# Two mixer layers (SSD, attention, gated delta) with feed-forward blocks

A Trainium2 kernel in Tile, and a series of changes to it. Each change is traced through the code, then its result is given.

Weight pieces are loaded by DMA into `raw` tiles and split into float32r `hi` and `lo` parts on ScalarE and on VectorE or GpSimd. `passes` then multiplies each piece in three matmuls per k step, accumulating in one of eight PSUM banks, and an `evac` function moves the result on. The mixers run as Python generators on a side list; `pump` steps them between groups of matmuls, so their instructions interleave with the weight tasks. Activations live in 77 slots of tag `m`, and the framework derives the semaphores from the reads and writes of each tile. In `ssd_group`, a matmul of `segL` and `segR` forms differences of cumulative sums, a second matmul adds the causal mask, and `Exp` times `CB` gives `M`.

## The inputs

The reference program's inputs, by name, type and shape:

~~~text
x: float32 [1, 512, 1024]
ffn1_pre_g: float32 [1, 1024]
ffn1_w_gate: float32 [1, 1024, 2816]
ffn1_w_up: float32 [1, 1024, 2816]
ffn1_w_down: float32 [1, 2816, 1024]
ffn1_post_g: float32 [1, 1024]
mix_pre_g: float32 [1, 1024]
w_in: float32 [1, 1024, 10272]
gate_b: float32 [1, 2048]
ssd_conv_w: float32 [1, 4, 3072]
ssd_conv_b: float32 [1, 3072]
ssd_dt_bias: float32 [1, 32]
ssd_A_log: float32 [1, 32]
ssd_D: float32 [1, 32]
ssd_norm_g: float32 [1, 2048]
ssd_w_branch: float32 [1, 2048, 1024]
da_lambda_q1: float32 [1, 64]
da_lambda_k1: float32 [1, 64]
da_lambda_q2: float32 [1, 64]
da_lambda_k2: float32 [1, 64]
da_subln_g: float32 [1, 128]
da_w_branch: float32 [1, 1024, 1024]
w_out: float32 [1, 1024, 1024]
mix_post_g: float32 [1, 1024]
ffn2_pre_g: float32 [1, 1024]
ffn2_w_gate: float32 [1, 1024, 2816]
ffn2_w_up: float32 [1, 1024, 2816]
ffn2_w_down: float32 [1, 2816, 1024]
ffn2_post_g: float32 [1, 1024]
norm1_g_2: float32 [1, 1024]
w_in_2: float32 [1, 1024, 8280]
gdn_conv_w_2: float32 [1, 4, 3072]
gdn_a_log_2: float32 [1, 8]
gdn_dt_bias_2: float32 [1, 8]
gdn_norm_g_2: float32 [1, 128]
idx_k_norm_g_2: float32 [1, 64]
branch_gate_b_2: float32 [1, 2048]
w_out_2: float32 [1, 1024, 1024]
norm2_g_2: float32 [1, 1024]
ffn_w_up_2: float32 [1, 1024, 5632]
ffn_conv_w_2: float32 [1, 3, 5632]
ffn_conv_b_2: float32 [1, 5632]
ffn_w_down_2: float32 [1, 2816, 1024]
final_g_2: float32 [1024]
~~~

## The kernel

This version passes the check below. Parts that the changes do not touch are left out, as marked.

~~~python
import math
from collections import deque
from contextlib import ExitStack
import numpy as np
import concourse.bass as bass
import concourse.tile as tile
from concourse import mybir
from concourse._compat import with_exitstack
from concourse.masks import make_identity
F32 = mybir.dt.float32
FR = mybir.dt.float32r
BF = mybir.dt.bfloat16
AF = mybir.ActivationFunctionType
OP = mybir.AluOpType
P = 128
T = 512
D = 1024
KD = 8
NF = 22
EPS = 1e-6
VEC = [("ffn1_pre_g", 8), ("ffn1_post_g", 8), ("mix_pre_g", 8), ("mix_post_g", 8),
       ("ffn2_pre_g", 8), ("ffn2_post_g", 8), ("norm1_g_2", 8), ("norm2_g_2", 8), ("final_g_2", 8),
       ("ssd_norm_g", 16), ("da_subln_g", 1), ("gdn_norm_g_2", 1), ("ffn_conv_w_2", 132), ("ffn_conv_b_2", 44)]
HALF = [("ssd_conv_w", 96), ("ssd_conv_b", 24), ("gate_b", 16), ("gdn_conv_w_2", 96), ("branch_gate_b_2", 16)]
ROW = [("ssd_dt_bias", 32), ("ssd_A_log", 32), ("ssd_D", 32), ("da_lambda_q1", 64), ("da_lambda_k1", 64),
       ("da_lambda_q2", 64), ("da_lambda_k2", 64), ("gdn_a_log_2", 8), ("gdn_dt_bias_2", 8), ("idx_k_norm_g_2", 64)]
VOFF, ROFF = {}, {}
# ... lines 28 to 35 left out
NV = _o
# ... lines 37 to 40 left out
NR = _o
BIG = 1e30
BUD1, BUD2 = 1, 4
YA = 1
YB = (1, 1)
YC = (1, 1)
YD = (1, 1)
YE = 3
Y1, Y2 = 2, 2
Y3, Y4 = 3, 5
YG = 4, 2, 1
YP = 1, 3, 2, 2
R1, R2, RS, NS = 5, 9, 3, 3
ALL, HA, HB = slice(0, T), slice(0, T // 2), slice(T // 2, T)
WAIT = "wait"
class Piece:
    def __init__(self, src, k0, nk, cols):
        self.src, self.k0, self.nk, self.cols = src, k0, nk, cols
        self.hi = self.lo = self.raw = None
class Task:
    tm = False
    def __init__(self, pieces, x, evac):
        self.pieces, self.x, self.evac = pieces, x, evac
class TokTask:
    tm = True
    def __init__(self, pieces, x, evac):
        self.pieces, self.x, self.evac = pieces, x, evac
class Stream:
    def __init__(self, gen, rate):
        self.gen, self.rate, self.credit, self.done, self.blocked, self.free = gen, rate, 0.0, False, False, False
    def step(self):
        if not self.done:
            try:
                n = next(self.gen)
                self.blocked = n is WAIT
                if n and not self.blocked:
                    self.credit -= n - 1
            except StopIteration:
                self.done = True
class Kern:
    RAW, SPL, SA = 3, 4, 2
    RATE_SSD, RATE_ATT = 1.0, 0.8
    RATE_PRE, RATE_GRP, RATE_DSA, RATE_IDX = 1.0, 1.0, 1.0, 1.0
    def __init__(self, ctx, tc, ap, out, stop=None):
        self.tc, self.nc, self.ap, self.out, self.stop = tc, tc.nc, ap, out, stop
        self.cp = ctx.enter_context(tc.tile_pool(name="const", bufs=1))
        self.wp = ctx.enter_context(tc.tile_pool(name="w", bufs=1))
        self.mp = ctx.enter_context(tc.tile_pool(name="m", bufs=77))
        self.sp = ctx.enter_context(tc.tile_pool(name="small", bufs=24))
        self.dp = ctx.enter_context(tc.tile_pool(name="dr", bufs=1, space=bass.MemoryType.DRAM))
        self.dseg = self.dp.tile([2, P, P], F32, name="dseg")
        self.dA = self.dp.tile([64, 2 * T], F32, name="dA")
        self.dT = self.dp.tile([P, 2 * T], F32, name="dT")
        self.dgdn = self.dp.tile([2, 64, P], F32, name="dgdn")
        self.dh = [self.dp.tile([P, T], F32, name=f"dh{k}") for k in range(KD)]
        self.pp = ctx.enter_context(tc.tile_pool(name="ps", bufs=8, space=bass.MemoryType.PSUM))
        ctx.enter_context(tc.manual_schedule())
        self.n = 0
        self.queue = []
        self.nload = self.nsplit = 0
        self.side = deque()
        self.lo_eng = "v"
        self.budget, self.BUDGET = 0, BUD1
    def nm(self, s):
        self.n += 1
        return f"{s}{self.n}"
    def m(self, name="m", dt=F32, shape=(P, T)):
        return self.mp.tile(list(shape), dt, name=self.nm(name), tag="m")
    def small(self, w, name="sm", dt=F32, tag="sm", bufs=None):
        return self.sp.tile([P, w], dt, name=self.nm(name), tag=tag, bufs=bufs)
    def psd(self):
        return self.pp.tile([P, T], F32, name=self.nm("pd"), tag="b")
    def pss(self):
        return self.pp.tile([P, T], F32, name=self.nm("pq"), tag="b")
    def load(self, j):
        p = self.queue[j]
        n = p.nk * p.cols
        p.raw = self.wp.tile([P, 1024], F32, name=self.nm("wr"), tag="raw", bufs=self.RAW)
        self.nc.sync.dma_start(p.raw[:, :n], p.src)
    def split(self, j):
        while self.nload < min(j + self.RAW - 1, len(self.queue)):
            self.load(self.nload)
            self.nload += 1
        nc, p = self.nc, self.queue[j]
        n = p.nk * p.cols
        p.hi = self.wp.tile([P, 1024], FR, name=self.nm("wh"), tag="hi", bufs=self.SPL)
        p.lo = self.wp.tile([P, 1024], FR, name=self.nm("wl"), tag="lo", bufs=self.SPL)
        nc.scalar.activation(p.hi[:, :n], p.raw[:, :n], AF.Copy)
        eng = nc.vector if self.lo_eng == "v" else nc.gpsimd
        eng.tensor_tensor(p.lo[:, :n], p.raw[:, :n], p.hi[:, :n].bitcast(F32), op=OP.subtract)
        p.raw = None
    def ahead(self, j):
        while self.nsplit < min(j + 1, len(self.queue)):
            self.split(self.nsplit)
            self.nsplit += 1
    def passes(self, ps, piece, kk, x, first, last, cs=ALL):
        nc = self.nc
        xh, xl = (t[:, cs] for t in x(piece.k0 + kk))
        ps = ps[:, cs]
        c = piece.cols
        hi, lo = piece.hi[:, kk * c:(kk + 1) * c], piece.lo[:, kk * c:(kk + 1) * c]
        nc.tensor.matmul(ps, hi, xh, start=first, stop=False)
        nc.tensor.matmul(ps, hi, xl, start=False, stop=False)
        nc.tensor.matmul(ps, lo, xh, start=False, stop=last)
    def run_batch(self, tb, nxt, hooks, steps=((ALL, None),)):
        pcs = [t.pieces[0] for t in tb]
        for t in tb:
            assert len(t.pieces) == 1 and t.pieces[0].nk == KD
        self.ahead(self.pos + len(tb) - 1)
        pss = [self.psd() for _ in tb]
        for cs, step in steps:
            kb = KD if cs is HA else 5
            for k in range(KD):
                if step:
                    step(k)
                if k < kb:
                    for t, pc, ps in zip(tb, pcs, pss):
                        self.passes(ps, pc, k, t.x, k == 0, k == KD - 1, cs)
            for t, pc, ps in zip(tb, pcs, pss):
                for k in range(kb, KD):
                    self.passes(ps, pc, k, t.x, False, k == KD - 1, cs)
        self.pos += len(tb)
        self.ahead(self.pos + 1)
# ... lines 164 to 172 left out
    def boundary(self, tasks, rows, steps, nxt):
# ... lines 174 to 177 left out
        for cs in (HA, HB):
            for u, (t, pc) in enumerate(units):
# ... lines 180 to 196 left out
                if end:
                    t.evac(ps, cs)
        if not rows:
            return
        st = {}
# ... lines 202 to 211 left out
        def step_b(k):
            steps(k + 2, HB, st["b"])
        return (HA, step_a), (HB, step_b)
    def run_task(self, t):
# ... lines 216 to 218 left out
        for pi, pc in enumerate(t.pieces):
            assert self.queue[self.pos] is pc
            self.ahead(self.pos + self.SA)
            for kk in range(pc.nk):
                last = kk == pc.nk - 1
                self.passes(ps, pc, kk, t.x, pi == 0 and kk == 0, pi == len(t.pieces) - 1 and last)
                if kk % 3 == 2 and not last:
                    self.pump()
            self.pos += 1
            if pi < len(t.pieces) - 1:
                self.pump()
        self.evac(t, ps)
        self.pump()
    def run_tok(self, t):
        nc = self.nc
# ... lines 234 to 252 left out
    def run(self, seq):
        for t in seq:
            if callable(t):
                t()
            else:
                self.run_task(t)
    def evac(self, t, *a):
        r = t.evac(*a)
        if r is not None:
            s = self.start(r)
            s.free = True
            s.step()
    def start(self, gen, rate=1.0):
        s = Stream(gen, rate)
        self.side.append(s)
        return s
    def after(self, *keys):
        for k in keys:
            while k in self.streams and not self.streams[k].done:
                yield WAIT
    def finish(self, s):
        while not s.done:
            s.step()
            if s.blocked and not s.done:
                for o in list(self.side):
                    if o is not s:
                        o.step()
    def pump(self):
        self.budget = min(self.budget + self.BUDGET, self.BUDGET + 1)
        for s in list(self.side):
            s.credit = min(s.credit + s.rate, 1 + s.rate)
            if s.credit >= 1 and not s.done and (s.free or self.budget >= 1):
                s.credit -= 1
                s.step()
                if not s.free and not s.blocked:
                    self.budget -= 1
            if s.done:
                self.side.remove(s)
    def plan(self, seq):
        for t in seq:
            if not callable(t):
                self.queue += t.pieces
# ... lines 295 to 307 left out
    def rows2(self, r, cs=ALL):
        rb = self.pss()
        for i in range(cs.start // P, cs.stop // P):
            self.nc.tensor.transpose(rb[:, i * P:(i + 1) * P], r[:, i:i + 1].to_broadcast([P, P]), self.ident)
        return rb
    def warm(self, func):
        w = self.small(1)
        self.nc.scalar.activation(w, self.ones[:, 0:1], func)
    def vec(self, name, i):
        o = VOFF[name] + i
        return self.pv[:, o:o + 1]
    def make_x(self, k, gname, x, cs=ALL):
# ... lines 320 to 325 left out
        nc.vector.scalar_tensor_tensor(xl, h, self.vec(gname, k), xh.bitcast(F32), op0=OP.mult, op1=OP.subtract)
    def acc_sq(self, st, src, first, cs=ALL, last=False):
        nc = self.nc
        if first and st["acc"] is None:
# ... lines 330 to 335 left out
    def pre_rows1(self):
        self.pre_r = self.rows1(self.pre_acc["acc"], D, False)
    def pre_rows2(self):
        rb = self.rows2(self.pre_r)
        self.rb = self.m("rb")
        self.nc.scalar.activation(self.rb, rb, AF.Copy)
        self.rhalf = self.sp.tile([P, 4], F32, name=self.nm("rh"), tag="rh", bufs=2)
        self.nc.vector.tensor_scalar(self.rhalf, self.pre_r, 0.5, None, op0=OP.mult)
    def post_steps(self, y, post_g, next_g):
# ... lines 345 to 347 left out
        def post(k, cs, rb):
            v = y[k][:, cs]
            nc.vector.scalar_tensor_tensor(v, v, self.vec(post_g, k), rb[:, cs], op0=OP.mult, op1=OP.mult)
        def add(k, cs):
            h = self.h[k][:, cs]
            nc.vector.tensor_tensor(h, h, y[k][:, cs], op=OP.add)
        def nxt(k, cs):
            self.make_x(k, next_g, x, cs)
            self.acc_sq(st, self.h[k][:, cs], k == 0, cs)
# ... lines 357 to 368 left out
        return step
    def wtile(self, name, g, nk, cols=P, k0=0):
        a = self.ap[name]
        return Piece(a[g, :, k0 * cols:(k0 + nk) * cols], k0, nk, cols)
    def ffn_tasks(self, wg, wu, wd):
        A = {}
        st = {}
        nc = self.nc
        def ev_gate(f):
            def ev(ps):
                t = self.m("g")
                nc.vector.tensor_tensor(t, ps, self.rb, op=OP.mult)
                nc.scalar.activation(t, t, AF.Silu)
                st["g"] = t
            return ev
# ... lines 384 to 399 left out
        return up, self.down_tasks(wd, A), A
    def down_tasks(self, wd, A, parts=((0, 8), (8, 7), (15, 7))):
        y = [None] * KD
        st = {"acc": None}
        nc = self.nc
        def ev_down(f):
            def ev(ps, cs=ALL):
                last = cs is not ALL
                if y[f] is None:
                    y[f] = self.m("y")
                if last:
                    self.acc_sq(st, ps[:, cs], f == 0, cs, last)
                    nc.scalar.activation(y[f][:, cs], ps[:, cs], AF.Copy)
                else:
                    nc.vector.tensor_copy(y[f], ps)
                    self.acc_sq(st, ps, f == 0)
                if f == 4:
                    self.warm(AF.Sqrt)
            return ev
        down = []
        for f in range(KD):
            down.append(Task([self.wtile(wd, f, n, k0=k0) for k0, n in parts], lambda k: A[k], ev_down(f)))
        down[0].y, down[0].st = y, st
        return down
    def transposes(self, dst, srcs):
        for i, a in enumerate(srcs):
            n = a.shape[0]
            self.nc.tensor.transpose(dst[:, i * P:i * P + n], a, self.ident[0:n, 0:n])
    def conv_silu(self, ps, name, nch, f, bias):
# ... lines 429 to 432 left out
        w = [self.vec(name, j * nch + f) for j in range(4)]
        if bias is not None:
            nc.scalar.activation(a, x, AF.Identity, scale=w[3], bias=bias)
        else:
            nc.scalar.activation(a, x, AF.Copy, scale=w[3])
        yield
        for j in (2, 1, 0):
# ... lines 440 to 445 left out
        return a
    def split_to(self, src, g):
        nc = self.nc
        hi = self.m("sh", FR)
        nc.scalar.activation(hi, src, AF.Copy, scale=g)
        lo = self.m("sl", FR)
        nc.vector.scalar_tensor_tensor(lo, src, g, hi.bitcast(F32), op0=OP.mult, op1=OP.subtract)
        return hi, lo
    def stack_split(self, x, eng):
        nc = self.nc
        u, v = self.m("su", FR), self.m("sv", FR)
        lo, hi = slice(0, 64), slice(64, P)
        nc.scalar.activation(u[lo], x[lo], AF.Copy)
        nc.scalar.activation(v[hi], x[hi], AF.Copy)
        yield
        eng.tensor_tensor(u[hi], x[lo], u[lo].bitcast(F32), op=OP.subtract)
        eng.tensor_tensor(v[lo], x[hi], v[hi].bitcast(F32), op=OP.subtract)
        return u, v
    def stack_dup(self, x, eng):
        nc = self.nc
        u, v, r = self.m("du", FR), self.m("dv", FR), self.m("dr", FR)
        lo, hi = slice(0, 64), slice(64, P)
        nc.scalar.activation(u[lo], x[lo], AF.Copy)
        nc.scalar.activation(v[hi], x[hi], AF.Copy)
        yield
        nc.scalar.activation(u[hi], x[lo], AF.Copy)
        nc.scalar.activation(v[lo], x[hi], AF.Copy)
        eng.tensor_tensor(r[lo], x[lo], u[lo].bitcast(F32), op=OP.subtract)
        eng.tensor_tensor(r[hi], x[hi], v[hi].bitcast(F32), op=OP.subtract)
        return u, v, r
    def stack_mm(self, ps, q, k, m, qs, w):
        r = slice(64 * m, 64 * m + 64)
        self.nc.tensor.matmul(ps[:, :w], q[m][:, qs], k[m][:, :w], start=True, stop=False)
        self.nc.tensor.matmul(ps[:, :w], q[m][r, qs], k[2][r, :w], start=False, stop=True)
    def softplus(self, v, w, out, mid):
        nc = self.nc
        a, e, s, d = (mid(w) for _ in range(4))
        nc.scalar.activation(a, v, AF.Abs)
        nc.scalar.activation(e, a, AF.Exp, scale=-1.0)
        nc.vector.tensor_scalar(s, e, 1.0, None, op0=OP.add)
        nc.scalar.activation(a, s, AF.Ln)
        nc.vector.scalar_tensor_tensor(d, s, -1.0, e, op0=OP.add, op1=OP.subtract)
        nc.vector.reciprocal(s, s)
        nc.vector.tensor_tensor(d, d, s, op=OP.mult)
        nc.vector.tensor_tensor(a, a, d, op=OP.subtract)
        nc.vector.scalar_tensor_tensor(out, v, 0.0, a, op0=OP.max, op1=OP.add)
    def keep(self, w, name, dt=F32):
        return self.sp.tile([P, w], dt, name=self.nm(name), tag=name, bufs=1)
    def mids(self):
        cur = {}
        def mid(w, dt=F32):
            t, n = cur.get(dt, (None, 4))
            if n == 4:
                t, n = self.m("mid", dt), 0
            cur[dt] = t, n + 1
            return t[:, n * P:n * P + w]
        return mid
    def row(self, name):
        o, n = ROFF[name]
        return self.pr[:, o:o + n]
    def ssd_consts(self):
        nc, cp = self.nc, self.cp
        t = self.m("ssdc")
        self.tri, self.allones = t[:, 0:P], t[:, P:2 * P]
        nc.gpsimd.memset(self.tri, 1.0)
        nc.gpsimd.affine_select(self.tri, self.tri, pattern=[[1, P]], compare_op=OP.is_ge, fill=0.0, base=0,
                                channel_multiplier=-1)
        nc.gpsimd.memset(self.allones, 1.0)
        self.identb = cp.tile([P, P], BF, name="identb")
        nc.vector.tensor_copy(self.identb, self.ident)
        self.maskb = cp.tile([P, P], BF, name="maskb")
        t = self.m("t")[:, 0:P]
        nc.gpsimd.memset(t, 0.0)
        nc.gpsimd.affine_select(t, t, pattern=[[1, P]], compare_op=OP.is_ge, fill=-BIG, base=0, channel_multiplier=-1)
        nc.vector.tensor_copy(self.maskb, t)
        self.segL = [self.m("segL", FR)[0:24].rearrange("p (h s) -> p h s", h=4) for _ in range(2)]
        self.segR = self.m("segR", FR)[0:24]
        for half in range(2):
            z = self.m("zl")[0:24].rearrange("p (h s) -> p h s", h=4)
            nc.gpsimd.memset(z, 1.0)
            w = self.m("zw")[0:24].rearrange("p (h s) -> p h s", h=4)
            nc.gpsimd.affine_select(w, z, pattern=[[-1, 4], [0, P]], compare_op=OP.is_equal, fill=0.0, base=-4 * half,
                                    channel_multiplier=1)
            nc.gpsimd.affine_select(z, z, pattern=[[-1, 4], [0, P]], compare_op=OP.is_equal, fill=0.0,
                                    base=-8 - 4 * half, channel_multiplier=1)
            nc.vector.tensor_tensor(self.segL[half], w, z, op=OP.add)
        z = self.m("zl")[0:24].rearrange("p (c l) -> p c l", c=4)
        w = self.m("zw")[0:24].rearrange("p (c l) -> p c l", c=4)
        nc.gpsimd.memset(z, -1.0)
        nc.gpsimd.affine_select(w, z, pattern=[[-1, 4], [0, P]], compare_op=OP.is_equal, fill=0.0, base=-16,
                                channel_multiplier=1)
        nc.gpsimd.affine_select(z, z, pattern=[[-1, 4], [0, P]], compare_op=OP.is_equal, fill=0.0, base=-20,
                                channel_multiplier=1)
        nc.vector.tensor_tensor(self.segR.rearrange("p (c l) -> p c l", c=4), w, z, op=OP.add)
        self.nega = cp.tile([P, 32], F32, name="nega")
        nc.scalar.activation(self.nega, self.row("ssd_A_log"), AF.Exp)
        nc.vector.tensor_scalar(self.nega, self.nega, -1.0, None, op0=OP.mult)
        t = self.m("ssdt").rearrange("p (i h c) -> p i h c", i=4, c=4)
        self.ssd_dt_tile, self.ssd_ea, self.ssd_dec, self.ssd_cd = (t[:, i] for i in range(4))
    def ssd_dt(self, u):
        nc = self.nc
        mid = self.mids()
        yield 2
        p = self.pss()
        self.transposes(p, [u[:, c * P:(c + 1) * P] for c in range(4)])
        v = mid(P)
        v3 = v.rearrange("p (h c) -> p h c", c=4)
        nc.vector.tensor_tensor(v3, p.rearrange("p (c x) -> p x c", c=4)[:, 0:32, :],
                                self.row("ssd_dt_bias").unsqueeze(2).to_broadcast([P, 32, 4]), op=OP.add)
        dt = self.ssd_dt_tile
        self.softplus(v, P, dt.rearrange("p h c -> p (h c)"), mid)
        a = mid(P)
        nc.vector.tensor_tensor(a.rearrange("p (h c) -> p h c", c=4), dt,
                                self.nega.unsqueeze(2).to_broadcast([P, 32, 4]), op=OP.mult)
        yield 5
        p = self.pss()
# ... lines 562 to 565 left out
        d = mid(P)
        nc.vector.tensor_tensor(d, p[:, P:2 * P], ac, op=OP.subtract)
        nc.scalar.activation(self.ssd_dec.rearrange("p h c -> p (h c)"), d, AF.Exp)
        nc.scalar.activation(self.ssd_cd.rearrange("p h c -> p (h c)"), p[:, P:2 * P], AF.Exp)
        nc.scalar.activation(self.ssd_ea.rearrange("p h c -> p (h c)"), ac, AF.Exp)
        yield 2
        p = self.pss()
        nc.tensor.transpose(p[:, 0:P], ac, self.ident)
        hi, lo = mid(P, FR), mid(P, FR)
        nc.scalar.activation(hi, p[:, 0:P], AF.Copy)
        nc.vector.tensor_tensor(lo, p[:, 0:P], hi.bitcast(F32), op=OP.subtract)
        nc.sync.dma_start(self.dseg[0], hi.bitcast(F32))
        nc.sync.dma_start(self.dseg[1], lo.bitcast(F32))
    def ssd_rows(self, g):
        nc = self.nc
        for i in range(2):
            nc.sync.dma_start(self.segR.bitcast(F32)[8 * i:8 * i + 8, :].rearrange("h (c l) -> h c l", c=4),
                              self.dseg[i].rearrange("(h c) l -> h c l", c=4)[8 * g:8 * g + 8])
            for j in range(2):
                nc.sync.dma_start(self.segL[j].bitcast(F32)[16 + 4 * i:20 + 4 * i],
                                  self.dseg[i].rearrange("(h c) l -> c h l", c=4)[:, 8 * g + 4 * j:8 * g + 4 * j + 4, :])
    def ssd_group(self, g, st):
        nc = self.nc
        hs = slice(8 * g, 8 * g + 8)
        def bc(t, c):
            return t[:, hs, c].unsqueeze(2).to_broadcast([P, 8, 64])
        def v8(t):
            return t.rearrange("p (h d) -> p h d", h=8)
        ch = [slice(c * P, (c + 1) * P) for c in range(4)]
        yield from self.after("dt", ("g", g - 1))
        while not ("B" in st and "C" in st and all(x is not None for x in st["x"])):
            yield WAIT
        BT, CT, xf = st["B"], st["C"], st["x"]
        self.ssd_rows(g)
        pb = self.pss()
        self.transposes(pb, [BT[:, s] for s in ch])
        bt = self.m("bt")
        nc.scalar.activation(bt, pb, AF.Copy)
        pc = self.pss()
        for s in ch:
            nc.tensor.matmul(pc[:, s], BT[:, s], CT[:, s], start=True, stop=True)
        CB = self.m("cb")
        nc.scalar.activation(CB, pc, AF.Copy)
        yield 3
        X, Dx, xd = [], [], []
        for c in range(4):
            px = self.pss()
            self.transposes(px, [xf[j][:, ch[c]] for j in range(4)])
            x, d = self.m("X"), self.m("Dx")
            nc.vector.tensor_tensor(v8(x), v8(px), bc(self.ssd_dt_tile, c), op=OP.mult)
            nc.vector.tensor_tensor(v8(d), v8(px), self.row("ssd_D")[:, hs].unsqueeze(2).to_broadcast([P, 8, 64]),
                                    op=OP.mult)
            X.append(x)
            Dx.append(d)
            if c < 3:
                t = self.m("xd")
                nc.gpsimd.tensor_tensor(v8(t), v8(x), bc(self.ssd_dec, c), op=OP.mult)
                xd.append(t)
            yield
        M, S = [], []
        for h in range(8):
            pe = self.pss()
            nc.tensor.matmul(pe, self.segL[h // 4][:, h % 4, :], self.segR, start=True, stop=False)
            nc.tensor.matmul(pe.rearrange("p (c l) -> p c l", c=4), self.identb,
                             self.maskb.unsqueeze(1).to_broadcast([P, 4, P]), start=False, stop=True)
            e = self.m("M")
            nc.scalar.activation(e, pe, AF.Exp)
            nc.vector.tensor_tensor(e, e, CB, op=OP.mult)
            M.append(e)
            if h % 2 and h < 7:
                c = h // 2
                ps = self.pss()
                nc.tensor.matmul(ps, bt[:, ch[c]], xd[c], start=True, stop=True)
                S.append(self.m("S"))
                if c == 0:
                    nc.vector.tensor_copy(S[0], ps)
                else:
                    nc.vector.tensor_tensor(S[c], Sd, ps, op=OP.add)
                if c < 2:
                    Sd = self.m("Sd")
                    nc.gpsimd.tensor_tensor(v8(Sd), v8(S[c]), bc(self.ssd_cd, c + 1), op=OP.mult)
            yield
        yield 2
        ss = self.sp.tile([P, 4], F32, name=self.nm("ss"), tag="ssdss", bufs=2)
        y = []
        for c in range(4):
            yd = self.pss()
            for h in range(8):
                nc.tensor.matmul(yd[:, h * 64:(h + 1) * 64], M[h][:, ch[c]], X[c][:, h * 64:(h + 1) * 64],
                                 start=True, stop=True)
            t = self.m("y")
# ... lines 657 to 666 left out
        for c in range(4):
            while len(st["z"]) < 4:
                yield WAIT
            nc.vector.scalar_tensor_tensor(y[c], y[c], self.rhalf[:, c:c + 1], st["z"][c], op0=OP.mult, op1=OP.mult)
# ... lines 671 to 685 left out
    def rpow(self, ss, n):
        w = ss.shape[1]
        v, r = self.small(w), self.small(w)
        self.nc.vector.tensor_scalar(v, ss, 1.0 / n, EPS, op0=OP.mult, op1=OP.add)
        self.nc.gpsimd.tensor_tensor(r, v, self.mhalf.to_broadcast([P, w]), op=OP.pow)
        return r
    def att_consts(self):
        nc, cp = self.nc, self.cp
        self.dist = self.m("dist")
        nc.gpsimd.iota(self.dist, pattern=[[-1, T]], base=384, channel_multiplier=1,
                       allow_small_or_imprecise_dtypes=True)
        self.pmask = self.m("pmask")
        nc.gpsimd.memset(self.pmask, 0.0)
        nc.gpsimd.affine_select(self.pmask, self.pmask, pattern=[[-1, T]], compare_op=OP.is_ge, fill=BIG, base=384,
                                channel_multiplier=1)
        t = self.m("t")
        dots = self.small(2)
        for i in range(2):
            nc.vector.tensor_tensor(t[:, 0:64], self.row(f"da_lambda_q{i + 1}"), self.row(f"da_lambda_k{i + 1}"),
                                    op=OP.mult)
            nc.vector.tensor_reduce(dots[:, i:i + 1], t[:, 0:64], axis=mybir.AxisListType.X, op=OP.add)
        nc.scalar.activation(dots, dots, AF.Exp)
        self.neglam = cp.tile([P, 1], F32, name="neglam")
        lam_init = 0.8 - 0.6 * math.exp(-0.3 * 0)
        nc.vector.tensor_tensor(self.neglam, dots[:, 1:2], dots[:, 0:1], op=OP.subtract)
        nc.vector.tensor_scalar(self.neglam, self.neglam, -lam_init, None, op0=OP.add)
        self.subg = cp.tile([P, 1], F32, name="subg")
        nc.vector.tensor_scalar(self.subg, self.vec("da_subln_g", 0), 1.0 - lam_init, None, op0=OP.mult)
    def att_head(self, h, st):
        nc = self.nc
        yield
        yield from self.after(("h", h - 2))
        while not all(p in st for p in "qkv"):
            yield WAIT
        q, k, v = st["q"], st["k"], st["v"]
        ch = [slice(c * P, (c + 1) * P) for c in range(4)]
        slope = 2.0 ** (-8.0 * (h + 1) / 8)
        pv = self.pss()
# ... lines 724 to 730 left out
        E = {}
# ... lines 732 to 757 left out
        def pv_mm(i):
            for j in range(i + 1):
                nc.tensor.matmul(po[:, ch[i]], E[i][:, ch[j]], vt[:, ch[j]], start=j == 0, stop=j == i)
# ... lines 761 to 796 left out
    def mixer1_seq(self):
        nc = self.nc
        G = [dict(x=[None] * 4, z=[]) for _ in range(4)]
        H = [dict() for _ in range(8)]
        S = self.streams
        X = lambda k: self.x[k]
        self.ssd_y = [None] * KD
        merged = self.merged = {}
        def w(g):
            return [self.wtile("win", g, KD)]
        def ev_dt(ps):
            u = self.m("u")
            nc.vector.tensor_tensor(u, ps, self.rb, op=OP.mult)
            S["dt"] = self.start(self.ssd_dt(u), 0.5)
        def ev_conv(g, part, j, f):
            def ev(ps):
                a = yield from self.conv_silu(ps, "ssd_conv_w", 24, f, self.vec("ssd_conv_b", f))
                if part == "x":
                    G[g]["x"][j] = a
                else:
                    G[g][part] = a
            return ev
        def ev_z(g):
            def ev(i, ps):
                t = self.m("zt")
                nc.scalar.activation(t, ps, AF.Tanh, scale=self.rhalf[:, i:i + 1])
                nc.vector.scalar_tensor_tensor(t, t, 1.0, ps, op0=OP.add, op1=OP.mult)
                G[g]["z"].append(t)
            return ev
        def ev_branch(g, f):
            def ev(ps):
                if g == 0:
                    self.ssd_y[f] = self.m("ya")
                    nc.vector.tensor_copy(self.ssd_y[f], ps)
                else:
                    nc.vector.tensor_tensor(self.ssd_y[f], self.ssd_y[f], ps, op=OP.add)
            return ev
# ... lines 834 to 871 left out
        def xbc(g):
            r = [Task(w(1 + 6 * g), X, ev_conv(g, "B", 0, 16 + g)), Task(w(2 + 6 * g), X, ev_conv(g, "C", 0, 20 + g))]
            for j in range(4):
                r.append(Task(w(3 + 6 * g + j), X, ev_conv(g, "x", j, 4 * g + j)))
            return r
        def z(g):
            pcs = [Piece(self.ap["wz"][g, :, 1024 * i:1024 * (i + 1)], 2 * i, 2, T) for i in range(4)]
            return [TokTask(pcs, X, ev_z(g))]
        def branch(g):
            return [Task([Piece(self.ap["wsb"][g, f], 0, 4, P)], lambda k: G[g]["yT"][k], ev_branch(g, f))
                    for f in range(8)]
        def qkv(h):
            r = [Task(w(25 + 3 * h + i), X, ev_qkv(h, p)) for i, p in enumerate("qkv")]
            return r + [lambda: S.__setitem__(("h", h), self.start(self.att_head(h, H[h]), self.RATE_ATT))]
        def ssd(g):
            def go():
                S["g", g] = self.start(self.ssd_group(g, G[g]), self.RATE_SSD)
            return [go]
        def fin(*key):
            return [lambda: self.finish(S[key])]
        gts = [dict() for _ in range(8)]
        def gate(b, *fs):
            return [Task(w(49 + 8 * b + f), X, ev_gate(b, f, gts[f])) for f in fs]
# ... lines 895 to 939 left out
    def misc_rows(self, u):
# ... lines 941 to 943 left out
        def keep(n, w=32):
            return self.keep(w, n)
        def hc(t):
            return t.rearrange("p (h c) -> p h c", c=4)
# ... lines 948 to 968 left out
        G = mid(64)
# ... lines 970 to 1024 left out
    def gdn_pre(self, h, st, pair):
        nc = self.nc
        ch = [slice(c * P, (c + 1) * P) for c in range(4)]
        def v4(t):
            return t.rearrange("p (c d) -> p c d", c=4)
        def bc(t):
            return t[:, 4 * h:4 * h + 4].unsqueeze(2).to_broadcast([P, 4, P])
# ... lines 1032 to 1036 left out
        ss, v, r = (self.sp.tile([P, 8], F32, name=self.nm("gs"), tag="gs", bufs=9) for _ in range(3))
# ... lines 1038 to 1051 left out
        GB = v4(self.m("GB"))
# ... lines 1053 to 1082 left out
        AA = {}
# ... lines 1084 to 1093 left out
    def gdn_solve(self, A):
        nc = self.nc
        W = self.m("W")
# ... lines 1097 to 1104 left out
        C = [None, None]
# ... lines 1106 to 1135 left out
    def gdn_group(self, hs, H):
        nc = self.nc
        ch = [slice(c * P, (c + 1) * P) for c in range(4)]
        U = [(u, e) for u in range(8) for e in range(2)]
        def un(t, u, e):
            return t[64 * e:64 * e + 64, 64 * u:64 * u + 64]
        def rep(t, n=8):
            return t.unsqueeze(1).to_broadcast([P, n, 64])
        def v8(t):
            return t.rearrange("p (u i) -> p u i", u=8)
        yield from self.after(*(("pre", h) for h in hs))
        A = [H[hs[0]]["A"], H[hs[2]]["A"]]
        Tm = yield from self.gdn_solve(A)
        V, R = [None, None], [None, None]
# ... lines 1150 to 1204 left out
        S = Sd = None
        on = []
        for c in range(4):
            vn = self.m("vn")
            po = self.pss()
            for e in range(2):
# ... lines 1211 to 1236 left out
                S = S2
# ... lines 1238 to 1310 left out
    def dsa_head(self, h, st, KV):
# ... lines 1312 to 1316 left out
        E = {}
# ... lines 1318 to 1336 left out
        def pv(i):
            for j in range(i + 1):
                nc.tensor.matmul(po[:, ch[i]], vt[:, ch[j]], E[i][:, ch[j]], start=j == 0, stop=j == i)
# ... lines 1340 to 1362 left out
    def mixer2_seq(self):
        nc = self.nc
        X = lambda k: self.x[k]
        S = self.streams
        H = [dict() for _ in range(8)]
        Dh = [dict() for _ in range(8)]
        KV = {}
        iq = [None] * 4
        mixed, pair = {}, {}
        def task(i, ev):
            return Task([self.wtile("win2", i, KD)], X, ev)
        def ev_misc(ps):
            u = self.m("u")
            nc.vector.tensor_tensor(u, ps, self.rb, op=OP.mult)
            S["misc"] = self.start(self.misc_rows(u), 1.0)
        def ev_conv(h, i, part):
            def ev(ps):
                H[h][part] = yield from self.conv_silu(ps, "gdn_conv_w_2", 24, 8 * i + h, None)
            return ev
        def ev_to(d, key, neg=False):
            def ev(ps):
                a = d[key] = self.m("pr")
                if neg:
                    nc.vector.scalar_tensor_tensor(a, ps, -1.0, self.rb, op0=OP.mult, op1=OP.mult)
                else:
                    nc.vector.tensor_tensor(a, ps, self.rb, op=OP.mult)
            return ev
        def ev_iq(i):
            def ev(ps):
                a = self.m("pr")
                nc.vector.tensor_tensor(a, ps, self.rb, op=OP.mult)
                yield
                iq[i] = yield from self.stack_split(a, nc.vector)
            return ev
# ... lines 1397 to 1400 left out
                def tr():
                    p = self.pss()
                    self.transposes(p, [a[:, c * P:(c + 1) * P] for c in range(4)])
                    KV["v", g] = self.m("vt")
                    nc.scalar.activation(KV["v", g], p, AF.Copy)
                    yield
# ... lines 1407 to 1429 left out
        def combine(h):
# ... lines 1431 to 1441 left out
            yield
            lo = self.m("ml", FR)
            nc.vector.scalar_tensor_tensor(lo, t, 0.5, hi.bitcast(F32), op0=OP.mult, op1=OP.subtract)
            mixed[h] = (hi, lo)
        def pre(h):
            def go():
                S["pre", h] = self.start(self.gdn_pre(h, H[h], pair), self.RATE_PRE)
            return go
        def grp(i):
            def go():
                S["grp", i] = self.start(self.gdn_group(list(range(4 * i, 4 * i + 4)), H), self.RATE_GRP)
            return go
        def fin(*key):
            return lambda: self.finish(S[key])
        def gdn(h):
            return [task(1 + 3 * h + i, ev_conv(h, i, p)) for i, p in enumerate("qkv")] + [pre(h)]
        def dq(h):
            def go():
                S["dsa", h] = self.start(self.dsa_head(h, Dh[h], KV), self.RATE_DSA)
            return [task(33 + h, ev_to(Dh[h], "q", True)), go]
        def index():
            S["idx",] = self.start(self.dsa_index(iq), self.RATE_IDX)
# ... lines 1464 to 1473 left out
        def zg(h):
            return [task(41 + h, ev_z(h)), task(49 + h, ev_gate(0, h))]
# ... lines 1476 to 1485 left out
            def ev(ps, cs=ALL):
                nc.vector.tensor_tensor(self.h[f][:, cs], self.h[f][:, cs], ps[:, cs], op=OP.add)
                self.make_x(f, "norm2_g_2", self.x2, cs)
                self.acc_sq(st, self.h[f][:, cs], f == 0, cs)
                if f == 4:
                    self.warm(AF.Sqrt)
            return ev
        self.x2 = [None] * KD
        seq += [Task([self.wtile("wo2", f, KD)], lambda k: mixed[k], ev_out(f)) for f in range(8)]
        return seq
    def spill_h(self):
        for k in range(KD):
            self.nc.sync.dma_start(self.dh[k], self.h[k])
            self.h[k] = None
    def load_h(self):
        for k in range(KD):
            self.h[k] = self.m("h")
            self.nc.sync.dma_start(self.h[k], self.dh[k])
    def ffn_conv_tasks(self, wu, wd):
        A, st = {}, {}
        nc = self.nc
        def ev_up(f, gate):
            def ev(ps):
# ... lines 1509 to 1512 left out
                w = [self.vec("ffn_conv_w_2", 44 * j + c) for j in range(3)]
                nc.scalar.activation(a, x, AF.Identity, scale=w[2], bias=self.vec("ffn_conv_b_2", c))
                for j in (1, 0):
                    s = 2 - j
                    nc.vector.scalar_tensor_tensor(a[:, s:], x[:, :T - s], w[j], a[:, s:], op0=OP.mult, op1=OP.add)
                if gate:
                    nc.scalar.activation(a, a, AF.Silu)
                    st["g"] = a
                    return
                t = st["g"]
                nc.vector.tensor_tensor(t, t, a, op=OP.mult)
                ah = self.m("ah", FR)
                nc.scalar.activation(ah, t, AF.Copy)
                al = self.m("al", FR)
                nc.gpsimd.tensor_tensor(al, t, ah.bitcast(F32), op=OP.subtract)
                A[f] = (ah, al)
            return ev
        up = []
        for f in range(NF):
            for i in range(2):
                up.append(Task([self.wtile(wu, f + NF * i, KD)], lambda k: self.x[k], ev_up(f, i == 0)))
        fs = self.fin_st = {"acc": None}
        def ev_down(f):
            def ev(ps, cs=ALL):
                nc.vector.tensor_tensor(self.h[f][:, cs], self.h[f][:, cs], ps[:, cs], op=OP.add)
                self.acc_sq(fs, self.h[f][:, cs], f == 0, cs, last=cs is not ALL)
                if f == 4:
                    self.warm(AF.Sqrt)
            return ev
        parts = ((0, 8), (8, 7), (15, 7))
        down = [Task([self.wtile(wd, f, n, k0=k0) for k0, n in parts], lambda k: A[k], ev_down(f))
                for f in range(KD)]
        return up, down
    def final_step(self, k, cs, rb):
        if k < KD:
            nc = self.nc
            o = self.m("fo")
            nc.vector.scalar_tensor_tensor(o[:, cs], self.h[k][:, cs], self.vec("final_g_2", k), rb[:, cs],
                                           op0=OP.mult, op1=OP.mult)
            nc.sync.dma_start(self.out[k * P:(k + 1) * P, cs], o[:, cs])
    def consts(self):
        nc = self.nc
        self.pr = self.cp.tile([P, NR], F32, name="pr")
        a = self.ap["pr"]
        nc.sync.dma_start(self.pr, bass.AP(tensor=a.tensor, offset=a.offset, ap=[[0, P], [1, NR]]))
        self.ident = self.cp.tile([P, P], F32, name="ident")
        make_identity(nc, self.ident)
        self.ones = self.cp.tile([P, 2], F32, name="ones")
        nc.vector.memset(self.ones, 1.0)
        self.mhalf = self.cp.tile([P, 1], F32, name="mhalf")
        nc.vector.memset(self.mhalf, -0.5)
        self.eps1 = self.cp.tile([P, 1], F32, name="eps1")
        nc.vector.memset(self.eps1, EPS)
        self.eps4 = self.cp.tile([P, 1], F32, name="eps4")
        nc.vector.memset(self.eps4, 4 * EPS)
    def late_consts(self):
        nc = self.nc
        nc.vector.tensor_scalar(self.pv[:, H0:NV], self.pv[:, H0:NV], 0.5, None, op0=OP.mult)
        self.ssd_consts()
        self.att_consts()
    def build(self):
# ... lines 1574 to 1583 left out
        self.pv = self.cp.tile([P, NV], F32, name="pv")
        nc.sync.dma_start(self.pv, self.ap["pv"])
        self.h = [self.m("h") for _ in range(KD)]
        for k in range(KD):
            nc.sync.dma_start(self.h[k], self.ap["xT"][k * P:(k + 1) * P, :])
            if k < 3:
                self.load(k)
# ... lines 1591 to 1596 left out
        def first(k):
# ... lines 1598 to 1601 left out
            if k == KD - 1:
                self.acc_sq(self.pre_acc, self.h[k - 1], False)
                self.acc_sq(self.pre_acc, self.h[k], False)
        for k in range(3):
            self.make_x(k, "ffn1_pre_g", self.x)
# ... lines 1607 to 1612 left out
        self.load_h()
        steps = self.boundary(m1[-3:], lambda: (m1o.st["acc"], D, False),
                              self.post_steps(m1o.y, "mix_post_g", "ffn2_pre_g"), f2[0])
        self.lo_eng = "v"
# ... lines 1617 to 1628 left out
        self.run(f3[1][:-1])
        for _, step in self.boundary(f3[1][-1:], lambda: (self.fin_st["acc"], D, False), self.final_step, None):
            for k in range(KD):
                step(k)
    def ffn(self, parts, post_g, next_g, then, nxt):
        up, down, A = parts
        self.run(up[4:])
        self.run(down[:1])
        then()
        self.run(down[1:-1])
        self.lo_eng = "g"
        return self.boundary(down[-1:], lambda: (down[0].st["acc"], D, True),
                             self.post_steps(down[0].y, post_g, next_g), nxt)
@with_exitstack
def kernel_body(ctx: ExitStack, tc: tile.TileContext, ap: dict, out: bass.AP, stop=None):
    Kern(ctx, tc, ap, out, stop).build()
def _tiles(w, cols=P):
    k, f = w.shape
    return np.ascontiguousarray(w.reshape(k // P, P, f // cols, cols).transpose(2, 1, 0, 3)).reshape(
        f // cols, P, k // P * cols)
# ... lines 1649 to 1667 left out
def _cols(v):
    return np.asarray(v).reshape(-1, P).T
# ... lines 1670 to 1706 left out
def kernel(**inputs):
# ... lines 1708 to 1711 left out
    ap = {k: nc.dram_tensor(f"in_{k}", v.shape, mybir.dt.from_np(v.dtype), kind="ExternalInput").ap()
          for k, v in arrays.items()}
    out = nc.dram_tensor("out_0", (D, T), F32, kind="ExternalOutput").ap()
# ... lines 1715 to 1719 left out
~~~

## The check

Each version is built for the chip and then run in the instruction-level simulator with its race detector on. The run must end, and the outputs must be finite and agree with the reference within bounds. A version can fail by a data race (a PSUM bank conflict among them), a semaphore race, a deadlock, NaN or inf, wrong values, a read of memory that it has not written, or a refusal by the build. The simulator fills memory that was never written with NaN and refuses most reads of bytes that still belong to an earlier tile. Tile gives a tile its slot at its first write; tiles of one tag take their slots in the order in which the code first writes them, while other ready work may be reordered; a deadlock over slots is found when the kernel is built.

## Change 1, to the kernel above

~~~diff
--- before.py
+++ after.py
@@ -513,16 +513,11 @@
         nc.gpsimd.memset(self.allones, 1.0)
         self.identb = cp.tile([P, P], BF, name="identb")
         nc.vector.tensor_copy(self.identb, self.ident)
-        self.maskb = cp.tile([P, P], BF, name="maskb")
-        t = self.m("t")[:, 0:P]
-        nc.gpsimd.memset(t, 0.0)
-        nc.gpsimd.affine_select(t, t, pattern=[[1, P]], compare_op=OP.is_ge, fill=-BIG, base=0, channel_multiplier=-1)
-        nc.vector.tensor_copy(self.maskb, t)
         self.segL = [self.m("segL", FR)[0:24].rearrange("p (h s) -> p h s", h=4) for _ in range(2)]
         self.segR = self.m("segR", FR)[0:24]
         for half in range(2):
             z = self.m("zl")[0:24].rearrange("p (h s) -> p h s", h=4)
-            nc.gpsimd.memset(z, 1.0)
+            nc.gpsimd.memset(z, -1.0)
             w = self.m("zw")[0:24].rearrange("p (h s) -> p h s", h=4)
             nc.gpsimd.affine_select(w, z, pattern=[[-1, 4], [0, P]], compare_op=OP.is_equal, fill=0.0, base=-4 * half,
                                     channel_multiplier=1)
@@ -531,7 +526,7 @@
             nc.vector.tensor_tensor(self.segL[half], w, z, op=OP.add)
         z = self.m("zl")[0:24].rearrange("p (c l) -> p c l", c=4)
         w = self.m("zw")[0:24].rearrange("p (c l) -> p c l", c=4)
-        nc.gpsimd.memset(z, -1.0)
+        nc.gpsimd.memset(z, 1.0)
         nc.gpsimd.affine_select(w, z, pattern=[[-1, 4], [0, P]], compare_op=OP.is_equal, fill=0.0, base=-16,
                                 channel_multiplier=1)
         nc.gpsimd.affine_select(z, z, pattern=[[-1, 4], [0, P]], compare_op=OP.is_equal, fill=0.0, base=-20,
@@ -606,6 +601,8 @@
             nc.tensor.matmul(pc[:, s], BT[:, s], CT[:, s], start=True, stop=True)
         CB = self.m("cb")
         nc.scalar.activation(CB, pc, AF.Copy)
+        nc.gpsimd.affine_select(CB, CB, pattern=[[0, 4], [1, P]], compare_op=OP.is_ge, fill=0.0, base=0,
+                                channel_multiplier=-1)
         yield 3
         X, Dx, xd = [], [], []
         for c in range(4):
@@ -625,11 +622,10 @@
         M, S = [], []
         for h in range(8):
             pe = self.pss()
-            nc.tensor.matmul(pe, self.segL[h // 4][:, h % 4, :], self.segR, start=True, stop=False)
-            nc.tensor.matmul(pe.rearrange("p (c l) -> p c l", c=4), self.identb,
-                             self.maskb.unsqueeze(1).to_broadcast([P, 4, P]), start=False, stop=True)
+            nc.tensor.matmul(pe, self.segL[h // 4][:, h % 4, :], self.segR, start=True, stop=True)
             e = self.m("M")
-            nc.scalar.activation(e, pe, AF.Exp)
+            nc.scalar.activation(e, pe, AF.Relu)
+            nc.scalar.activation(e, e, AF.Exp, scale=-1.0)
             nc.vector.tensor_tensor(e, e, CB, op=OP.mult)
             M.append(e)
             if h % 2 and h < 7:
~~~

The change removes `maskb` and its matmul, swaps the signs of the constant rows in `segL` and `segR`, zeroes part of `CB` with `affine_select`, and computes `M` by `Relu` then `Exp` with scale -1. Two things are to be checked: whether `Exp` receives the original exponent at every unmasked position, and whether the `affine_select` on `CB` keeps exactly the positions that `maskb` kept in each chunk.

`ssd_rows` puts the `dseg` sums, a[s] at source position s, in rows 16 to 23 of each `segL`, and a[l] at output position l in rows 0 to 15 of `segR`. The one-hot rows facing them now hold 1 in `segR` and -1 in `segL`, so `pe` is a[s] - a[l]. Each step of the sum is a softplus times `nega`, which is minus an exponential, so a falls along a chunk. For l >= s, `pe` is nonnegative up to rounding, `Relu` passes it, and `scale=-1.0` gives `Exp` the original a[l] - a[s]. For l < s, `Relu` gives 0 and `Exp` gives 1.

`matmul(pc[:, s], BT[:, s], CT[:, s]` puts s on partitions and l on columns. The select's `[[0, 4], [1, P]]` with `channel_multiplier=-1` tests l - s >= 0 afresh in each of four chunks, the test that built `maskb`. It works on `CB` in SBUF after the ScalarE copy and before the eight multiplies by `CB`, all ordered by tracked accesses to that tile. Masked entries become 1 times 0.

Verdict: it passes the check.

Result: the version passed the check.

## Change 2, to the kernel above

~~~diff
--- before.py
+++ after.py
@@ -531,7 +531,7 @@
             nc.vector.tensor_tensor(self.segL[half], w, z, op=OP.add)
         z = self.m("zl")[0:24].rearrange("p (c l) -> p c l", c=4)
         w = self.m("zw")[0:24].rearrange("p (c l) -> p c l", c=4)
-        nc.gpsimd.memset(z, -1.0)
+        nc.gpsimd.memset(z, 1.0)
         nc.gpsimd.affine_select(w, z, pattern=[[-1, 4], [0, P]], compare_op=OP.is_equal, fill=0.0, base=-16,
                                 channel_multiplier=1)
         nc.gpsimd.affine_select(z, z, pattern=[[-1, 4], [0, P]], compare_op=OP.is_equal, fill=0.0, base=-20,
~~~

The change fills the constant rows of `segR` with 1.0 in place of -1.0 and leaves those of `segL` at 1.0. Two things are to be checked: whether the first matmul into `pe` still yields the difference of the two cumulative sums from `dseg`, and whether `Exp` of `pe` still gives the decay that multiplies `CB` in `M`.

The one-hot rows 0 to 15 of `segL` hold 1 and face the a[l] rows that `ssd_rows` writes into `segR`, where a is the cumulative sum kept in `dseg`. They contribute +a[l]. Rows 16 to 23 of `segL` hold a[s], and the rows of `segR` facing them are the ones built from `nc.gpsimd.memset(z, 1.0)`. Their product is +a[s], where -1.0 gave -a[s]. So the first matmul leaves a[l] + a[s] in `pe`, a sum and no longer a difference.

The mask matmul adds 0 for l >= s and -1e30 elsewhere, so masked entries still become 0. At unmasked entries `Exp` gives exp(a[l] + a[s]), which is the decay exp(a[l] - a[s]) times exp(2a[s]). The steps of a are a softplus times the negative `nega`, so a is negative, the exponent stays below zero and nothing overflows. On the diagonal, where the decay is 1, `e` holds exp(2a[s]). Each tile of `M` is too small by a factor that differs with s and with the head, and the `yd` matmuls carry it into the output.

Verdict: it gives wrong values.

Result: the version gave wrong values.

~~~text
output 0 (1, 512, 1024): relative error 5.854e-01 (under 2e-2 is asked for); farthest at (0, 451, 928): -6.008677959442139 for 87.6583480834961
~~~

## Change 3, to the kernel above

~~~diff
--- before.py
+++ after.py
@@ -522,7 +522,7 @@
         self.segR = self.m("segR", FR)[0:24]
         for half in range(2):
             z = self.m("zl")[0:24].rearrange("p (h s) -> p h s", h=4)
-            nc.gpsimd.memset(z, 1.0)
+            nc.gpsimd.memset(z, -1.0)
             w = self.m("zw")[0:24].rearrange("p (h s) -> p h s", h=4)
             nc.gpsimd.affine_select(w, z, pattern=[[-1, 4], [0, P]], compare_op=OP.is_equal, fill=0.0, base=-4 * half,
                                     channel_multiplier=1)
~~~

The change fills the constant rows of both `segL` tiles with -1.0 in place of 1.0 and leaves those of `segR` at -1.0. Two things are to be checked: whether `Exp` of `pe` stays finite and equal to the decay at unmasked positions, and whether the two matmul terms that read `dseg` rows enter `pe` with the signs the decay needs.

`nc.scalar.activation(e, pe, AF.Exp)` has no clamp, so its input must not be large and positive. Let a be the cumulative sum in `dseg`; its steps are a softplus times `nega`, which is minus an exponential, so a is negative and falls along a chunk. Before the edit `pe` was a[l] - a[s], at most 0 wherever l >= s. Now both constant parts are negative, and `pe` at those positions is -(a[l] + a[s]), a positive number. It is largest at l = s = 127, where it is twice the whole decay of the chunk. The mask matmul adds 0 there. fp32 `Exp` overflows near 88.7, which two sums of -44.4 reach; a head whose 128 steps average -0.35 passes it in its late corner, and `Exp` writes inf to `e`.

As for the signs, rows 0 to 15 give -1 times a[l], and rows 16 to 23 give a[s] times -1. The a[s] term is right and the a[l] term is reversed. Entries that stay finite are also wrong, but the infinite ones arise first, in the activation itself, before the multiply by `CB`.

Verdict: it produces NaN or inf.

Result: the version produced NaN or inf.

~~~text
NonfiniteError: dt.float32@pq587_3544_set:[[512, 128], [1, 512]]_acted has 6 nonfinite elements, 0.0091552734375%
~~~
